# A change to a kernel

A Trainium2 kernel in raw Bass. Each change is traced through the code before it is run; then its result is given, and at the end why.

## The inputs

From the reference program:

~~~python
D_MODEL = 1024
BATCH = 1
SEQ = 4096
DEPTH = 1
DEC_BATCH = 1
DEC_SEQ = 64
PAST_LEN = 4096
CHUNK = 64
RET_HEADS = 4
RET_DK = D_MODEL // 8
RET_DV = D_MODEL // 8
RET_WIDTH = RET_HEADS * RET_DV
ATT_HEAD_DIM = 64
ATT_Q_HEADS = (D_MODEL // 2) // ATT_HEAD_DIM
ATT_KV_HEADS = 2
ATT_GROUP = ATT_Q_HEADS // ATT_KV_HEADS
ATT_WIDTH = ATT_Q_HEADS * ATT_HEAD_DIM
WINDOW = 128
MIX_WIDTH = RET_WIDTH + ATT_WIDTH
IN_WIDTH = (2 * RET_HEADS * RET_DK + RET_HEADS * RET_DV + RET_WIDTH
            + ATT_WIDTH + 2 * ATT_KV_HEADS * ATT_HEAD_DIM + ATT_WIDTH)
ROPE_BASE = 10000.0
NORM_EPS = 1e-6
GN_EPS = 1e-5
kernel_name = "hymba_retention_swa_sink_stream_step"
_drawn_inputs = setup_inputs
def setup_inputs(seed: int = 0) -> dict:
    key = jax.random.key(seed)
    ks = jax.random.split(key, 16)
    f = jnp.float32
    D = D_MODEL
    x_prompt = jax.random.normal(ks[0], (BATCH, SEQ, D), f)
    x_sample = jax.random.normal(ks[1], (DEC_BATCH, DEC_SEQ, D), f)
    c_prompt = jax.random.normal(ks[2], (BATCH, D), f)
    c_sample = jax.random.normal(ks[3], (DEC_BATCH, D), f)
    state_ret = 0.5 * jax.random.normal(ks[4], (DEPTH, DEC_BATCH, RET_HEADS, RET_DK, RET_DV), f)
    cache_k = jax.random.normal(ks[5], (DEPTH, DEC_BATCH, WINDOW, ATT_KV_HEADS, ATT_HEAD_DIM), f)
    cache_v = jax.random.normal(ks[6], (DEPTH, DEC_BATCH, WINDOW, ATT_KV_HEADS, ATT_HEAD_DIM), f)
    norm_g = 1.0 + 0.02 * jax.random.normal(ks[7], (DEPTH, D), f)
    w_ada = 0.5 * jax.random.normal(ks[8], (DEPTH, D, 3 * D), f) * D ** -0.5
    b_ada = 0.01 * jax.random.normal(ks[9], (DEPTH, 3 * D), f)
    w_in = jax.random.normal(ks[10], (DEPTH, D, IN_WIDTH), f) * D ** -0.5
    sink = 0.5 * jax.random.normal(ks[11], (DEPTH, ATT_Q_HEADS), f)
    w_out = jax.random.normal(ks[12], (DEPTH, MIX_WIDTH, D), f) * MIX_WIDTH ** -0.5
    final_g = 1.0 + 0.02 * jax.random.normal(ks[13], (D,), f)
    return {"x_prompt": x_prompt, "x_sample": x_sample, "c_prompt": c_prompt, "c_sample": c_sample,
            "state_ret": state_ret, "cache_k": cache_k, "cache_v": cache_v,
            "norm_g": norm_g, "w_ada": w_ada, "b_ada": b_ada, "w_in": w_in, "sink": sink,
            "w_out": w_out, "final_g": final_g}
def setup_inputs(seed=0):
    import zlib
    import numpy as np
    out = dict(_drawn_inputs(seed))
    spreads = {}
    factors = {'sink': 38.765, 'final_g': 7.524}
    for name, (base, spread) in spreads.items():
        noise = np.random.default_rng([zlib.crc32(name.encode()), seed]).standard_normal(out[name].shape)
        drawn = base * np.exp(spread * noise) if base else spread * noise
        out[name] = __import__('jax').numpy.asarray(drawn.astype(out[name].dtype))
    for name, factor in factors.items():
        out[name] = (out[name] * factor).astype(out[name].dtype)
    return out
~~~

## The kernel

This version passes the check below. Parts that the changes do not touch are left out, as marked.

~~~python
import itertools
from contextlib import ExitStack
import concourse.bass as bass
from concourse import mybir
F32 = mybir.dt.float32
F32R = mybir.dt.float32r
ALU = mybir.AluOpType
ACT = mybir.ActivationFunctionType
P = 128
D = 1024
KC = D // P
SEQ = 4096
NT = SEQ // P
SAMPLE = NT
# ... lines 15 to 28 left out
def build_program(nc, x_prompt, x_sample, c_prompt, c_sample, state_ret, cache_k, cache_v, norm_g, w_ada,
# ... lines 30 to 34 left out
    with ctx:
        def sb(name, shape, dt=F32, where=ctx):
            return where.enter_context(nc.sbuf_tensor(name, shape, dt))
        def sem(name):
            return ctx.enter_context(nc.semaphore(name))
        wh = sb("wh", [P, 4, KC, COLS], F32R)
        wl = sb("wl", [P, 4, KC, COLS], F32R)
        hf = sb("hf", [P, KC, P])
        hh0 = sb("hh0", [P, KC, P], F32R)
        hl0 = sb("hl0", [P, KC, P], F32R)
# ... lines 45 to 61 left out
        stage4 = sb("stage4", [P, 2048], F32, opening)
        opening.close()
        hh1 = sb("hh1", [P, KC, P], F32R, phase_a)
        hl1 = sb("hl1", [P, KC, P], F32R, phase_a)
# ... lines 66 to 93 left out
        c_wide = k_t[:, 0:KC * 32].rearrange("p (k c) -> p k c", k=KC)
        bias_rows = sb("bias_rows", [P, COLS], F32, phase_a)
        phase_a.close()
        wkvh = sb("wkvh", [P, KC, KV], F32R)
        wkvl = sb("wkvl", [P, KC, KV], F32R)
# ... lines 99 to 114 left out
        yh = sb("yh", [P, KC, P], F32R)
        yl = sb("yl", [P, KC, P], F32R)
# ... lines 117 to 130 left out
        sinks = tiny_b[:, 72:80]
        xts = [xt0, xt1]
        hf_flat = hf[:, 0:4, :].rearrange("p k r -> p (k r)")
        hhs, hls = [hh0, hh1], [hl0, hl1]
        stages = [stage01[:, 0], stage01[:, 1], stage23[:, 0], stage23[:, 1], stage4[:, :]]
        bank = [ctx.enter_context(nc.psum_tensor(f"bank{i}", [P, COLS], F32)) for i in range(8)]
        za0, za1, xb0, xb1, qs_b, ky_b, out_b, upd_b = bank
        swap = xb1
        x_banks = (xb0, xb1), (out_b, upd_b)
        qv_b, kg_b, out0_b, out1_b = bank[0:4]
# ... lines 141 to 147 stand in the diff
        w_hi_done, w_lo_done, gate_rows, gate_stored, b_rows_loaded = (
            sem(n) for n in ("w_hi_done", "w_lo_done", "gate_rows", "gate_stored", "b_rows_loaded"))
        x_loaded, rope_loaded, h_stored, yr_stored = (sem(n) for n in ("x_loaded", "rope_loaded", "h_stored", "yr_stored"))
        ssq_done, rstd_mean, rstd_done, xn_done, x_transposed, h_done, hi_done, lo_done = (
            sem(n) for n in ("ssq_done", "rstd_mean", "rstd_done", "xn_done", "x_transposed", "h_done", "hi_done", "lo_done"))
        za_ready = sem("za_ready")
        zq_read, q_done, qt_done, zk_read, k_done, k_transposed, kt_done = (
            sem(n) for n in ("zq_read", "q_done", "qt_done", "zk_read", "k_done", "k_transposed", "kt_done"))
        q_mul, k_mul = sem("q_mul"), sem("k_mul")
        vdec_done, v_done, rg_tanh, rg_done, s_ready, st_done, out_ready, upd_ready, state_done = (
            sem(n) for n in ("vdec_done", "v_done", "rg_tanh", "rg_done", "s_ready", "st_done", "out_ready",
                             "upd_ready", "state_done"))
        gn_stat_done, gn_mv_done, gn_var_done, gn_rstd_done, gn_done, yr_done = (
            sem(n) for n in ("gn_stat_done", "gn_mv_done", "gn_var_done", "gn_rstd_done", "gn_done", "yr_done"))
        state_out, wide_set = sem("state_out"), sem("wide_set")
        rows_cleared, h_front, hi_front, lo_front = sem("rows_cleared"), sem("h_front"), sem("hi_front"), sem("lo_front")
        fixed_loaded, out_tab_loaded, last_yr_loaded, hb_loaded, yr_loaded, cache_loaded, newer_loaded, older_v_loaded, kv_out = (
            sem(n) for n in ("fixed_loaded", "out_tab_loaded", "last_yr_loaded", "hb_loaded", "yr_loaded", "cache_loaded", "newer_loaded",
                             "older_v_loaded", "kv_out"))
        xb_loaded = [sem(f"xb{u}_loaded") for u in range(2)]
        y_stored = [sem(f"y{u}_stored") for u in range(2)]
        b_set, b_split, bh_hi, zb_ready = (sem(n) for n in ("b_set", "b_split", "bh_hi", "zb_ready"))
        kv_done, aq_done, qk_turned, qk_hi, qk_lo, v_shifted, old_turned = (
            sem(n) for n in ("kv_done", "aq_done", "qk_turned", "qk_hi", "qk_lo", "v_shifted", "old_turned"))
        aqk_stored, aqk_loaded, g_stored, g_loaded = (
            sem(n) for n in ("aqk_stored", "aqk_loaded", "g_stored", "g_loaded"))
        p_stored = [sem(f"p{half}_stored") for half in range(2)]
        p_loaded = [sem(f"p{half}_loaded") for half in range(2)]
        sb_ready, max_done, bias_done, sarg_done, exp_done, pt_done, pv_ready = (
            sem(n) for n in ("sb_ready", "max_done", "bias_done", "sarg_done", "exp_done", "pt_done", "pv_ready"))
        ag_tanh, ag_done, den_done, rden_done, gate_scaled, gate_turned, ya_done, ya_hi, ya_lo = (
            sem(n) for n in ("ag_tanh", "ag_done", "den_done", "rden_done", "gate_scaled", "gate_turned", "ya_done",
                             "ya_hi", "ya_lo"))
        yr_turned, first_masked = sem("yr_turned"), sem("first_masked")
        q_stored, q_loaded, q_turned = sem("q_stored"), sem("q_loaded"), sem("q_turned")
        k_stored, k_loaded = sem("k_stored"), sem("k_loaded")
        xn_stored, xp_loaded, x_turned = sem("xn_stored"), sem("xp_loaded"), sem("x_turned")
        yr_hi, yr_split, o0_ready, o1_ready, o0_read, o1_read, x0_added, x1_added = (
            sem(n) for n in ("yr_hi", "yr_split", "o0_ready", "o1_ready", "o0_read", "o1_read", "x0_added", "x1_added"))
        fsq0_done, fsq_done, fsum_done, fmean_done, frstd_done, fin_done = (
            sem(n) for n in ("fsq0_done", "fsq_done", "fsum_done", "fmean_done", "frstd_done", "fin_done"))
        block = ctx.enter_context(nc.Block())
        def wait(eng, s, value):
            if not (isinstance(value, int) and value <= 0):
                eng.wait_ge(s, value)
        def phase_a_over(eng):
            eng.wait_ge(yr_done, SAMPLE + 1)
            eng.wait_ge(yr_stored, 16 * (SAMPLE + 1))
            eng.wait_ge(state_out, 32)
# ... lines 197 to 201 left out
        w_ada_k = w_ada.rearrange("(p k) n -> p k n", k=KC)
        pieces = [("ada", w_ada_k[:, k, 0:2 * D]) for k in range(KC)]
# ... lines 204 to 214 left out
        for n in range(len(pieces)):
            s = n % 4 if n < N_EARLY else n % 2
            if KC + 4 <= n < KC + 8:
                s = (4, 0, 1, 2)[n - KC - 4]
            slot_of.append(s)
            turns[s] += len(pieces[n][1]) if isinstance(pieces[n][1], list) else 1
            turn_of.append(turns[s])
        split_pieces = [n for n, p in enumerate(pieces) if p[0] in ("w", "kv")]
        split_no = {n: i for i, n in enumerate(split_pieces)}
        ada_no = {n: i for i, n in enumerate(n for n, p in enumerate(pieces) if p[0] in ("ada", "gate"))}
        def stage_view(n):
            ap = stages[slot_of[n]]
            if pieces[n][0] == "ada":
                return ap
            width = {"w": COLS, "gate": D, "kv": KV}[pieces[n][0]]
            return ap.rearrange("p (k n) -> p k n", n=width)
# ... lines 231 to 237 stand in the diff
            before = [m for m in range(n) if slot_of[m] == slot_of[n]]
            if before:
                wait_piece_used(eng, before[-1])
            if isinstance(pieces[n][1], list):
                for g, src in enumerate(pieces[n][1]):
                    eng.dma_start(stage_view(n)[g * HD:(g + 1) * HD], src).then_inc(stage_loaded[slot_of[n]], 16)
            else:
                eng.dma_start(stage_view(n), pieces[n][1]).then_inc(stage_loaded[slot_of[n]], 16)
        def arrived(eng, n):
            eng.wait_ge(stage_loaded[slot_of[n]], 16 * turn_of[n])
        def part_of(n, low):
            if pieces[n][0] == "kv":
                return (wkvl if low else wkvh)[:, :, :]
            g, k = pieces[n][2:]
            return (wl if low else wh)[:, g, k:k + 4, :]
        def free_of_phase_a(eng, n):
            if n > N_EARLY:
                eng.wait_ge(za_ready, 4 * SAMPLE + pieces[n][2] + 1)
        def split_hi(act, n):
            arrived(act, n)
            free_of_phase_a(act, n)
# ... lines 259 to 271 stand in the diff
            for t in range(2 * lead):
                slot(t // 2, t % 2)
            with eng.Fori(lead, NT // 2 - 1) as i:
                slot(i, 0)
                slot(i, 1)
            for t in range(NT - 2, last + 1):
                slot(t // 2, t % 2)
        def key_rows(rows):
            return aqk_row[rows, :, P:P + 32]
        def by_blocks(ap):
            return ap.rearrange("p (j e c) -> p e j c", j=4, e=2)
        def blocked(ap):
            return ap.rearrange("p (e j c) -> p e j c", e=2, j=4)
        def h_of(i, t):
            return (yh, yl) if static(i) and t == 1 else (hh0, hl0)
        def y_of(i, t):
            return (hh0, hl0) if static(i) and t == SAMPLE else (yh, yl)
# ... lines 289 to 306 left out
        def static(i):
            return isinstance(i, int)
# ... lines 309 to 311 left out
        def _(sp):
            for c, src in enumerate((c_prompt, c_sample)):
                sp.dma_start(c_in[:, c, :], src.rearrange("b (p k) -> (b p) k", k=KC)).then_inc(c_loaded, 16)
# ... lines 315 to 325 left out
            for n in range(4, FIRST_W + 2):
# ... lines 327 to 329 left out
            for n in range(FIRST_W + 2, FIRST_W + 4):
                load_piece(sp, n)
            sp.wait_ge(h_done, 1)
            sp.wait_ge(h_front, 1)
            sp.dma_start(h_dram[0], hf[:, :, :].rearrange("p k r -> p (k r)")).then_inc(h_stored, 16)
# ... lines 335 to 337 left out
            for n in range(FIRST_W + 4, FIRST_GATE):
                load_piece(sp, n)
            sp.dma_start(decay[:, :], decay_tab).then_inc(decay_loaded, 16)
# ... lines 341 to 345 left out
            def slot(i, u):
                t = 2 * i + u
                if static(i) and t == SAMPLE:
# ... lines 349 to 352 left out
                    sp.dma_start(hf[:, :, :].rearrange("p k r -> p (k r)"), h_dram[0]).then_inc(hb_loaded, 16)
# ... lines 354 to 373 left out
                if not static(i) or t + 1 <= SAMPLE:
                    wait(sp, h_done, t + 2)
                    sp.dma_start(h_dram[t + 1], hf[:, :, :].rearrange("p k r -> p (k r)")).then_inc(h_stored, 16)
                    wait(sp, zk_read, t + 1)
                    sp.dma_start(rope[:, :], rope_tab[t + 1]).then_inc(rope_loaded, 16)
                if static(i) and t == SAMPLE + 1:
                    sp.wait_ge(b_split, 1)
                    sp.dma_start(hf[:, :, :].rearrange("p k r -> p (k r)"), h_dram[1]).then_inc(hb_loaded, 16)
# ... lines 382 to 390 left out
                if static(i) and t < 4:
                    load_piece(sp, FIRST_GATE + t)
# ... lines 393 to 419 left out
            def aqk_out(i, u):
                t = 2 * i + u
                wait(sp, kv_done, t + 1)
# ... lines 423 to 426 left out
                if static(i) and t in (NT - 1, SAMPLE):
                    k_new, v_new = (k_prompt, v_prompt) if t == NT - 1 else (k_sample, v_sample)
                    sp.dma_start(k_new.rearrange("p (b c) -> p b c", b=4), key_rows(slice(0, P))).then_inc(kv_out, 16)
# ... lines 430 to 450 left out
            def slot_b(i, u):
# ... lines 452 to 456 left out
                if not static(i) or 1 <= t < SAMPLE:
                    wait(sp, b_split, t + 1)
                    sp.dma_start(hf[:, :, :].rearrange("p k r -> p (k r)"), h_dram[t + 1]).then_inc(hb_loaded, 16)
                if static(i) and t == SAMPLE:
                    sp.wait_ge(qk_turned, t)
                    sp.dma_start(key_rows(slice(0, HALF)), cache_k[HALF:P, :].rearrange("p (b c) -> p b c", b=4)
# ... lines 463 to 522 left out
        def _(pool):
            nc.gpsimd.memset(c_wide[:, :, :], 0.0).then_inc(wide_set, 1)
            nc.gpsimd.memset(bias_rows[:, :], 0.0).then_inc(rows_cleared, 1)
            nc.gpsimd.memset(neg_half, -0.5)
            nc.gpsimd.memset(norm_eps, NORM_EPS)
            nc.gpsimd.memset(gn_eps, GN_EPS)
            nc.gpsimd.memset(zero, 0.0).then_inc(const_set, 1)
            nc.gpsimd.memset(state[:, :], 0.0).then_inc(const_set, 1)
            def prep(i, u):
                t = 2 * i + u
                wait(pool, ssq_done, t + 1)
                nc.gpsimd.tensor_tensor(meansq, ssq[:, 0:1], norm_eps, ALU.add).then_inc(rstd_mean, 1)
                wait(pool, rstd_mean, t + 1)
                wait(pool, xn_done, t)
# ... lines 537 to 543 stand in the diff
                    wait(pool, gn_done, t - 1)
                    nc.gpsimd.tensor_tensor(gn_var, gn_mv[:, :, 1], gn_eps, ALU.add).then_inc(gn_var_done, 1)
                    wait(pool, gn_var_done, t)
                    nc.gpsimd.tensor_tensor(gn_rstd, gn_var, neg_half[:, 0:4], ALU.pow).then_inc(gn_rstd_done, 1)
                if static(i) and t == NT - 2:
                    pool.wait_ge(xn_done, NT)
# ... lines 550 to 560 stand in the diff
                nc.gpsimd.tensor_tensor(ak[:, 0, :], zero.to_broadcast([P, P]), zero.to_broadcast([P, P]), ALU.add)
            nc.gpsimd.memset(v_prev[:, :], 0.0).then_inc(b_set, 1)
            def slot_b(i, u):
                t = 2 * i + u
                if not static(i) or t >= 3:
                    wait(pool, fsq_done, t - 2)
                    wait(pool, fin_done, t - 3)
                    nc.gpsimd.tensor_tensor(meansq, ssq[:, 0:1], ssq[:, 1:2], ALU.add).then_inc(fsum_done, 1)
                    wait(pool, fsum_done, t - 2)
                    nc.gpsimd.tensor_tensor(meansq, meansq, norm_eps, ALU.add).then_inc(fmean_done, 1)
# ... lines 571 to 581 left out
        def _(act):
# ... lines 583 to 591 left out
            def modulate(i, u, sample=False, chunks=range(KC)):
# ... lines 593 to 600 left out
                if sample:
                    nc.scalar.activation(hf[:, :, 0:HALF], heads(xn[:, :], KC)[:, :, 0:HALF], ACT.Copy)
                for k in chunks:
# ... lines 604 to 608 left out
                    last = nc.scalar.activation(hf[:, k, lo:P], src, ACT.Identity, bias=h_shift[:, k, c:c + 1],
                                                scale=h_scale[:, k, c:c + 1])
                last.then_inc(h_done, 1)
            def split_hb(i, u):
# ... lines 613 to 620 left out
                nc.scalar.activation(h_of(i, t)[0][:, :, :], hf[:, :, :], ACT.Copy).then_inc(bh_hi, 1)
            def slot(i, u):
                t = 2 * i + u
                front = not static(i) or t <= SAMPLE
                back = not static(i) or t >= 1
                nxt = (i + (u + 1) // 2, (u + 1) % 2)
                if not static(i) or t + 1 <= SAMPLE:
                    if not (static(i) and t == 0):
                        square(*nxt)
                    if static(i) and t == 0:
# ... lines 631 to 636 stand in the diff
                    for n in range(B_Q, B_OUT):
                        split_hi(act, n)
                if front:
                    wait(act, vdec_done, t + 1)
                    wait(act, out_ready, t)
                    nc.scalar.activation(v_row[:, :], za0[:, :], ACT.Copy).then_inc(v_done, 1)
                if static(i) and t == SAMPLE + 1:
                    split_hb(0, 0)
                    for n in range(B_OUT, B_OUT_LATE):
                        split_hi(act, n)
                if front:
                    if pe_turns(i, t):
                        wait(act, k_transposed, 2 if t else 1)
                        wait(act, s_ready, t)
                        nc.scalar.activation(k_t[:, :], ky_b[:, :], ACT.Copy).then_inc(kt_done, 1)
                    wait(act, za_ready, 4 * t + 4)
                    wait(act, yr_done, t)
                    nc.scalar.activation(r_gate[:, :], za1[:, :], ACT.Tanh, scale=0.5).then_inc(rg_tanh, 1)
            square(0, 0)
# ... lines 656 to 661 stand in the diff
                split_hi(act, n)
            phase_tiles(act, slot, SAMPLE + 1, lead=3)
            act.wait_ge(out_ready, SAMPLE + 1)
            act.wait_ge(k_done, SAMPLE + 1)
            def softmax(i, u, half):
                t = 2 * i + u
                n = 2 * t + half + 1
                wait(act, bias_done, n)
                wait(act, pt_done, n - 2)
                p_out = p_in[:, half].rearrange("p b (g k c) -> p b g k c", g=2, k=3)
# ... lines 672 to 685 left out
            def kv_rows_out(i, u):
# ... lines 687 to 691 left out
                rows = slice(HALF if static(i) and t == SAMPLE else 0, P)
                nc.scalar.activation(key_rows(rows), kg_b[rows, 0:P].rearrange("p (b c) -> p b c", b=4), ACT.Copy)
                nc.scalar.activation(v_of(i, u)[rows, :], kg_b[rows, P:2 * P], ACT.Copy).then_inc(kv_done, 1)
            def aq_rows_out(i, u):
                t = 2 * i + u
                wait(act, zb_ready, 3 * t + 2)
                for g in range(2):
                    last = nc.scalar.activation(aqk_row[:, 2 * g:2 * g + 2, 0:P].rearrange("p e (j c) -> p e j c", j=4),
                                                by_blocks(qv_b[:, g * KV:(g + 1) * KV]), ACT.Copy)
                last.then_inc(aq_done, 1)
            def gate_tanh(i, u):
# ... lines 703 to 705 left out
                for g in range(2):
                    cols = slice(g * KV, (g + 1) * KV)
                    last = nc.scalar.activation(blocked(a_gates[u][:, cols]), by_blocks(ag_bank(i, t)[:, cols]), ACT.Tanh, scale=0.5)
                last.then_inc(ag_tanh, 1)
            def gated_hi(i, t):
# ... lines 711 to 714 left out
                nc.scalar.activation(y_of(i, t - 2)[0][:, 4:8, :].rearrange("p j (i r) -> p j i r", i=4),
                                     g_t[:, :, :, :].rearrange("p i j r -> p j i r"), ACT.Copy).then_inc(ya_hi, 1)
            def queries_hi(i, u):
# ... lines 718 to 720 left out
                for half in range(2):
                    nc.scalar.activation(pair_of(aq_h, half), queries_f(half), ACT.Copy)
                if static(i) and t == SAMPLE:
                    act.wait_ge(old_turned, 1)
                    nc.scalar.activation(ak_h[:, 0, :], old_keys_t, ACT.Copy)
                nc.scalar.activation(key_slots(ak_h, u).rearrange("p s (i r) -> p s i r", i=4),
                                     aqk_f[:, :, 4, :].unsqueeze(1).to_broadcast([P, 1 + u, 4, 32]),
                                     ACT.Copy).then_inc(qk_hi, 1)
# ... lines 729 to 744 left out
            def slot_b(i, u):
# ... lines 746 to 748 left out
                back = not static(i) or 2 <= t <= SAMPLE + 2
# ... lines 750 to 766 left out
                elif not static(i) or t >= 3:
                    squares_of_row()
                if back:
# ... lines 770 to 772 left out
                elif mid:
# ... lines 774 to 792 left out
        def _(dve):
# ... lines 794 to 801 left out
            V.tensor_scalar(c_silu, c_silu, 0.5, None, ALU.mult).then_inc(c_ready, 1)
            def normalise(i, u):
                t = 2 * i + u
                wait(dve, rstd_done, t + 1)
                V.tensor_scalar(xn[:, :], xt0[:, :], rstd, None, ALU.mult).then_inc(xn_done, 1)
            def turn_x(i, u):
                t = 2 * i + u
                wait(dve, xp_loaded, 4 * 16 * (t - 1))
                V.transpose(xn[:, :], xp[:, :]).then_inc(x_turned, 1)
            def split_h(i, u):
# ... lines 812 to 818 stand in the diff
                t = 2 * i + u
                wait(dve, bh_hi, t + 1)
                V.tensor_tensor(h_of(i, t)[1][:, :, :], hf[:, :, :], h_of(i, t)[0][:, :, :].bitcast(F32),
                                ALU.subtract).then_inc(b_split, 1)
            def decayed_values(t):
                wait(dve, za_ready, 4 * t + 3)
                V.tensor_tensor(heads(v_dec[:, :]), heads(za0[:, :]), vdec.unsqueeze(2).to_broadcast([P, RH, DK]),
                                ALU.mult).then_inc(vdec_done, 1)
            def rotate(t, z, row, zread, mul, done):
                z4 = z[:, :].rearrange("p (h e d) -> p h e d", h=RH, e=2)
# ... lines 829 to 836 left out
            def slot(i, u):
                t = 2 * i + u
                front = not static(i) or t <= SAMPLE
                back = not static(i) or t >= 1
                nxt = (i + (u + 1) // 2, (u + 1) % 2)
                more = not static(i) or t + 1 <= SAMPLE
# ... lines 843 to 846 left out
                if more and not (static(i) and t == 0):
                    normalise(*nxt)
                if back:
                    wait(dve, s_ready, t)
                    wait(dve, out_ready, t - 1)
                    if static(i) and t == 1:
                        dve.wait_ge(decay_loaded, 16)
# ... lines 854 to 865 left out
                if static(i) and t == 0:
                    for n in range(FIRST_W + 4, FIRST_W + 6):
                        split_lo(dve, n)
                if back:
# ... lines 870 to 878 left out
                    for h in range(RH):
                        cols = slice(h * DK, (h + 1) * DK)
# ... lines 881 to 885 left out
                if more and not (static(i) and t == 0):
                    turn_x(*nxt)
                if back:
                    wait(dve, gn_rstd_done, t)
                    wait(dve, yr_stored, 16 * (t - 1))
                    for h in range(RH):
                        cols = slice(h * DK, (h + 1) * DK)
                        last = V.tensor_scalar(r_out[:, cols], out_b[:, cols], gn_mv[:, h, 0:1], gn_rstd[:, h:h + 1],
                                               ALU.subtract, ALU.mult)
                    last.then_inc(gn_done, 1)
                    wait(dve, gn_done, t)
                    wait(dve, rg_done, t)
                    V.scalar_tensor_tensor(r_out[:, :], r_out[:, :], 0.5, r_gate[:, :], ALU.mult, ALU.mult).then_inc(yr_done, 1)
                if front:
                    wait(dve, za_ready, 4 * t + 2)
                    wait(dve, upd_ready, t)
                    wait(dve, q_done, t + 1)
                    rotate(t, za1, k_row, zk_read, k_mul, k_done)
                    if static(i) and t == 0:
                        split_lo(dve, FIRST_W + 6)
                        dve.wait_ge(tab_loaded, 32)
# ... lines 907 to 912 stand in the diff
                    else:
                        wait(dve, q_loaded, 4 * 16 * t)
                        V.transpose(q_t[:, :], q_row[:, :]).then_inc(q_turned, 1)
                        wait(dve, q_turned, t + 1)
# ... lines 917 to 923 stand in the diff
                    for h in range(RH):
                        V.tensor_scalar(state_s[:, h * DK:(h + 1) * DK], state_s[:, h * DK:(h + 1) * DK],
                                        GAMMA[h] ** -HALF, None, ALU.mult)
                if front:
                    if not (static(i) and t == 0):
                        decayed_values(t)
                    if static(i) and t == SAMPLE:
                        for n in range(B_GATE, B_OUT):
                            split_lo(dve, n)
                    wait(dve, rg_tanh, t + 1)
# ... lines 934 to 937 left out
                if static(i) and t == 4:
                    dve.wait_ge(ada_used, KC + 4)
                    dve.wait_ge(b_rows_loaded, 64)
                    for j in range(4):
                        rows = slice(32 * j, 32 * j + 2)
# ... lines 943 to 945 left out
            dve.wait_ge(ada_used, KC)
# ... lines 947 to 960 left out
            last.then_inc(mod_ready, 1)
            dve.wait_ge(mod_ready, 1)
            dve.wait_ge(x_transposed, 1)
            for k in range(KC // 2):
                last = V.tensor_scalar(hf[:, k, :], xb0[:, k * P:(k + 1) * P], h_scale[:, k, 0:1],
                                       h_shift[:, k, 0:1], ALU.mult, ALU.add)
            last.then_inc(h_front, 1)
            front = slice(0, KC // 2)
            dve.wait_ge(h_front, 1)
            V.tensor_copy(hh0[:, front, :], hf[:, front, :]).then_inc(hi_front, 1)
# ... lines 971 to 978 stand in the diff
                split_lo(dve, n)
            normalise(0, 1)
            for n in range(FIRST_W + 2, FIRST_W + 4):
                split_lo(dve, n)
            phase_tiles(dve, slot, SAMPLE + 1, lead=3)
            dve.wait_ge(out_ready, SAMPLE + 1)
            def row_max(i, u, half):
                t = 2 * i + u
                n = 2 * t + half + 1
                wait(dve, sb_ready, n)
                wait(dve, sarg_done, n - 1)
                for g in range(2):
                    if static(i) and t == 0:
                        for outside in (slice(0, P), slice(3 * HALF, 4 * HALF)):
                            V.tensor_scalar(s_banks[2 * half + g][:, outside], s_banks[2 * half + g][:, outside], 0.0, MASKED,
                                            ALU.mult, ALU.add).then_inc(first_masked, 1)
                        dve.wait_ge(first_masked, 4 * half + 2 * g + 2)
                    m = 4 * half + 2 * g
                    last = V.tensor_reduce(s_max[:, m:m + 2], s_banks[2 * half + g][:, 0:6 * HALF].rearrange("p (c k) -> p c k", c=2),
                                           mybir.AxisListType.X, ALU.max)
                last.then_inc(max_done, 1)
                hs = slice(4 * half, 4 * half + 4)
                wait(dve, max_done, n)
                wait(dve, exp_done, n - 2)
                V.scalar_tensor_tensor(s_bias[:, hs], s_max[:, hs], -SCORE_SCALE, neg_sink[:, hs], ALU.mult,
                                       ALU.min).then_inc(bias_done, 1)
                wait(dve, bias_done, n)
                V.tensor_tensor(sink_arg[:, hs], s_bias[:, hs], neg_sink[:, hs], ALU.subtract).then_inc(sarg_done, 1)
# ... lines 1007 to 1012 left out
            def split_yr(i, u):
# ... lines 1014 to 1021 left out
                turned = hf[:, 4:8, :] if static(i) and t == NT - 1 else yr_f
                V.transpose(turned[:, :, :].rearrange("p k r -> p (k r)"),
                            hf_flat if last_one else yr_in[:, :]).then_inc(yr_turned, 1)
                if static(i) and t == NT - 1:
                    row_max(i + 1, 0, 0)
                    row_max(i + 1, 0, 1)
# ... lines 1028 to 1035 left out
                V.tensor_tensor(y_lo[:, 0:4, :], turned[:, :, :], y_hi[:, 0:4, :].bitcast(F32), ALU.subtract).then_inc(yr_split, 1)
# ... lines 1037 to 1044 left out
            def gated_lo(i, t):
# ... lines 1046 to 1048 left out
                V.tensor_tensor(y_lo[:, 4:8, :].rearrange("p j (i r) -> p j i r", i=4), ya,
                                y_hi[:, 4:8, :].rearrange("p j (i r) -> p j i r", i=4).bitcast(F32),
                                ALU.subtract).then_inc(ya_lo, 1)
# ... lines 1052 to 1081 left out
            def queries_lo(i, u):
                t = 2 * i + u
                wait(dve, qk_hi, t + 1)
                for half in range(2):
                    V.tensor_tensor(pair_of(aq_l, half), queries_f(half), pair_of(aq_h, half).bitcast(F32), ALU.subtract)
                if static(i) and t == SAMPLE:
                    dve.wait_ge(old_turned, 1)
                    V.tensor_tensor(ak_l[:, 0, :], old_keys_t, ak_h[:, 0, :].bitcast(F32), ALU.subtract)
                V.tensor_tensor(key_slots(ak_l, u).rearrange("p s (i r) -> p s i r", i=4),
                                aqk_f[:, :, 4, :].unsqueeze(1).to_broadcast([P, 1 + u, 4, 32]),
                                key_slots(ak_h, u).rearrange("p s (i r) -> p s i r", i=4).bitcast(F32),
                                ALU.subtract).then_inc(qk_lo, 1)
# ... lines 1094 to 1116 left out
            def first_tiles():
# ... lines 1118 to 1122 left out
                last.then_inc(const_set, 1)
                dve.wait_ge(const_set, 3)
                split_hb(1, 0)
                gate_of(0, 1)
                row_max(0, 0, 0)
                row_max(0, 0, 1)
                split_yr(0, 0)
                turn_queries(1)
                scale_gate(1, 1)
                queries_lo(0, 1)
# ... lines 1133 to 1140 stand in the diff
                scale_gate(2, 0)
                gate_of(1, 0)
                split_hb(1, 1)
                queries_lo(1, 0)
                dve.wait_ge(out_tab_loaded, 32)
                first_out(1, 0)
                second_out(1, 0)
                turn_p(0, 1, 0)
                turn_p(0, 1, 1)
                turn_gate(2, 0)
            def slot_b(i, u):
# ... lines 1152 to 1154 left out
                back = not static(i) or 2 <= t <= SAMPLE + 2
# ... lines 1156 to 1161 left out
                if back:
                    gated(i, t)
                if mid and not (static(i) and t == SAMPLE + 1):
                    row_max(*prev, 0)
                    row_max(*prev, 1)
                if back:
# ... lines 1168 to 1173 left out
                if back and not (static(i) and t - 2 >= NT - 1):
# ... lines 1175 to 1196 left out
                if back:
# ... lines 1198 to 1209 left out
        def _(pe):
            mm = nc.tensor.matmul
            def dense(out, xh, xl, weights, part=(0, 1, 2), chunks=range(KC), first=True, last=True):
# ... lines 1213 to 1222 left out
            def transpose_x(t):
                pe.wait_ge(xn_done, t + 1)
                for k in range(KC):
# ... lines 1226 to 1230 left out
            for k in range(KC):
# ... lines 1232 to 1234 left out
                for j in range(4):
                    last = mm(out_b[32 * j:32 * j + 32, :], c_wide[:, k, :], stages[slot_of[k]][:, j * COLS:(j + 1) * COLS],
                              start=k == 0, stop=k == KC - 1, tile_position=(0, 32 * j))
# ... lines 1238 to 1242 left out
            def dense_first(out, g):
                if g == 0:
                    pe.wait_ge(w_hi_done, 1)
                    pe.wait_ge(hi_front, 1)
                    dense(out, hh0, hl0, group(0), part=(0,), chunks=range(4), last=False)
                    pe.wait_ge(lo_front, 1)
                    dense(out, hh0, hl0, group(0), part=(2,), chunks=range(4), first=False, last=False)
                    pe.wait_ge(w_hi_done, 2)
                    pe.wait_ge(hi_done, 1)
                    dense(out, hh0, hl0, group(0), part=(0,), chunks=range(4, 8), first=False, last=False)
# ... lines 1253 to 1266 stand in the diff
                wait(pe, b_split, t + 1)
# ... lines 1268 to 1275 stand in the diff
            def slot(i, u):
                t = 2 * i + u
                front = not static(i) or t <= SAMPLE
                back = not static(i) or t >= 1
                first = static(i) and t == 0
                h_hi, h_lo = hhs[u], hls[u]
                if front:
                    if first:
                        dense_first(za0[:, :], 0).then_inc(za_ready, 1)
                    else:
                        wait(pe, lo_done, t + 1)
                        wait(pe, v_done, t)
                        dense(za0[:, :], h_hi, h_lo, group(0)).then_inc(za_ready, 1)
                if back:
# ... lines 1290 to 1292 left out
                    for h in range(RH):
                        c = slice(h * DK, (h + 1) * DK)
# ... lines 1295 to 1298 left out
                    for h in range(RH):
                        c = slice(h * DK, (h + 1) * DK)
# ... lines 1301 to 1304 left out
                    for h in range(RH):
                        c = slice(h * DK, (h + 1) * DK)
# ... lines 1307 to 1310 left out
                if static(i) and t == SAMPLE + 1:
                    dense_kv(0, 0)
                    pe.wait_ge(w_lo_done, split_no[B_GATE - 1] + 1)
                    pe.wait_ge(v_done, SAMPLE + 1)
                    dense(qv_b[:, :], hh0, hl0, group(0)).then_inc(zb_ready, 1)
                    pe.wait_ge(w_lo_done, split_no[B_OUT - 1] + 1)
                    dense(ag_bank(0, 0)[:, :], hh0, hl0, group(1)).then_inc(zb_ready, 1)
                if first:
                    transpose_x(1)
                if front:
# ... lines 1321 to 1325 left out
                    if pe_turns(i, t):
                        wait(pe, q_done, t + 1)
                        wait(pe, st_done, t)
                        for h in range(RH):
                            c = slice(h * DK, (h + 1) * DK)
# ... lines 1331 to 1337 left out
                if front:
                    wait(pe, zk_read, t + 1)
                    early, late = ((0, 2), (1,)) if first else ((0, 1), (2,))
                    if first:
                        pe.wait_ge(w_hi_done, 8)
                    dense(za1[:, :], h_hi, h_lo, group(3), part=early, last=False)
                    if pe_turns(i, t):
                        wait(pe, k_done, t + 1)
                        for h in range(RH):
                            c = slice(h * DK, (h + 1) * DK)
                            last = nc.tensor.transpose(ky_b[:, c], k_row[:, c], ident[:, :])
# ... lines 1349 to 1355 stand in the diff
                        n = FIRST_GATE + s
                        arrived(pe, n)
                        for kk in range(2):
                            for j in range(4):
                                last = mm(xb0[32 * j:32 * j + 2, 0:KV], c_silu[:, 2 * s + kk, :],
                                          stage_view(n)[:, kk, j * KV:(j + 1) * KV], start=s == 0 and kk == 0,
                                          stop=s == 3 and kk == 1, tile_position=(0, 32 * j))
                        last.then_inc(ada_used, 1)
            phase_tiles(pe, slot, SAMPLE + 1, lead=3)
            def scores(i, u):
                t = 2 * i + u
                if static(i) and t == 0:
                    pe.wait_ge(b_set, 2)
                wait(pe, qk_hi, t + 1)
                wait(pe, qk_lo, t + 1)
                for half in range(2):
                    wait(pe, exp_done, 2 * (t - 1) + half + 1)
                    for c in range(2):
                        for n, (q, k) in enumerate(((aq_h, ak_h), (aq_h, ak_l), (aq_l, ak_h))):
                            for g in range(2):
                                rows = slice(g * HD, (g + 1) * HD)
                                last = mm(s_banks[2 * half + g][:, c * 3 * HALF:(c + 1) * 3 * HALF],
                                          q[rows, 2 * half + c, :],
                                          window(k, rows, u, c), start=n == 0, stop=n == 2, tile_position=(g * HD, 0))
                    last.then_inc(sb_ready, 1)
            def weigh(i, u):
# ... lines 1382 to 1387 left out
                wait(pe, kv_done, t + 1)
# ... lines 1389 to 1393 left out
                for c in range(2):
                    v = newer if c else v_prev
                    for g in range(2):
                        cols = slice(g * HD, (g + 1) * HD)
                        mm(weighed(i, t, c)[cols, :], v[:, cols], p_t[:, :, g, 2 * c, :], start=True, stop=False,
                           tile_position=(0, g * HD))
                for g in range(2):
                    cols = slice(g * HD, (g + 1) * HD)
                    for c in range(2):
                        rows = slice(c * HALF, (c + 1) * HALF)
                        v = v_prev if c else newer
                        last = mm(weighed(i, t, c)[cols, :], v[rows, cols], p_t[rows, :, g, 1, :], start=False, stop=True,
                                  tile_position=(c * HALF, g * HD))
                last.then_inc(pv_ready, 1)
            def first_tiles():
                dense_kv(0, 1)
                pe.wait_ge(aq_done, 1)
                dense(qv_b[:, :], *h_of(0, 1), group(0)).then_inc(zb_ready, 1)
                dense(ag_bank(0, 1)[:, :], *h_of(0, 1), group(1)).then_inc(zb_ready, 1)
                scores(0, 0)
# ... lines 1414 to 1425 stand in the diff
                weigh(0, 0)
                pe.wait_ge(ya_done, 1)
                dense(kg_b[:, :], *h_of(1, 2), group(1)).then_inc(zb_ready, 1)
                pe.wait_ge(ya_hi, 1)
                pe.wait_ge(ya_lo, 1)
                dense(out0_b[:, :], *y, group(2), chunks=range(4, 8), first=False).then_inc(o0_ready, 1)
                dense(out1_b[:, :], *y, group(3), chunks=range(4, 8), first=False).then_inc(o1_ready, 1)
                dense_kv(1, 1)
                weigh(0, 1)
            def slot_b(i, u):
# ... lines 1436 to 1438 left out
                back = not static(i) or 2 <= t <= SAMPLE + 2
# ... lines 1440 to 1444 left out
                if mid and not (static(i) and t == SAMPLE + 1):
                    scores(*prev)
                if front:
# ... lines 1448 to 1452 left out
                    wait(pe, kv_done, t + 1)
                    dense(kg_b[:, :], *h_of(i, t), group(1)).then_inc(zb_ready, 1)
                if back:
                    y = y_of(i, t - 2)
                    wait(pe, yr_split, t - 1)
                    if not (static(i) and t > SAMPLE):
# ... lines 1459 to 1463 left out
                        if static(i) and t == SAMPLE:
                            dense(out1_b[:, :], *y, group(3), part=(0, 1), last=False)
                            scores(i, u)
# ... lines 1467 to 1532 left out
~~~

## The check

Each version is built for the chip and then run in the instruction-level simulator with its race detector on. The run must end, and the outputs must be finite and agree with the reference within bounds. A version can fail by a data race, a semaphore race, a deadlock, NaN or inf, wrong values, a read of memory that it has not written, or a refusal by the build. The simulator fills memory that was never written with NaN and refuses most reads of bytes that still belong to an earlier tile. The race detector takes semaphore waits and drains, with what follows from them, as order. Queue order serves between TensorE's matmuls and transposes, except in the row-tile case below; on another engine it does not order a compute instruction's write after an earlier compute instruction's read, whatever the distance. It also counts as data races, when nothing orders them, two engines on one PSUM bank and 32-partition quadrant, reads included; two matmuls from different row tiles of one tiling mode into one bank and quadrant; and two Pool instructions in which different Q7 cores both read or both write the same 16 partitions, the cores being counted from each operand's start partition. A wait on an engine's compute instruction covers its earlier compute instructions. Most reads of SBUF or PSUM bytes last written under another tensor's name are refused, padding included.

## Change 1, to the kernel above

~~~diff
--- before.py
+++ after.py
@@ -141,7 +141,7 @@
         s_banks = bank[4:8]
         c_loaded, mod_loaded, tab_loaded, state_loaded = (sem(n) for n in ("c_loaded", "mod_loaded", "tab_loaded", "state_loaded"))
         stage_loaded = [sem(f"stage{n}_loaded") for n in range(5)]
-        w_rest_done, decay_loaded = sem("w_rest_done"), sem("decay_loaded")
+        decay_loaded = sem("decay_loaded")
         c_tanh, c_ready, const_set, ada_used, mod_rows_out, mod_transposed, mod_ready = (
             sem(n) for n in ("c_tanh", "c_ready", "const_set", "ada_used", "mod_rows_out",
                              "mod_transposed", "mod_ready"))
@@ -231,7 +231,6 @@
         def wait_piece_used(eng, n):
             if n in split_no:
                 eng.wait_ge(w_lo_done, split_no[n] + 1)
-                eng.wait_ge(w_rest_done, min(split_no[n] + 1, 8))
             else:
                 eng.wait_ge(ada_used, ada_no[n] + 1)
         def load_piece(eng, n):
@@ -259,13 +258,8 @@
             nc.scalar.activation(part_of(n, False), stage_view(n), ACT.Copy).then_inc(w_hi_done, 1)
         def split_lo(dve, n):
             dve.wait_ge(w_hi_done, split_no[n] + 1)
-            own = slice(0, 3) if n < FIRST_GATE else slice(None)
-            nc.vector.tensor_tensor(part_of(n, True)[:, own, :], stage_view(n)[:, own, :], part_of(n, False)[:, own, :].bitcast(F32),
+            nc.vector.tensor_tensor(part_of(n, True), stage_view(n), part_of(n, False).bitcast(F32),
                                     ALU.subtract).then_inc(w_lo_done, 1)
-        def split_rest(pool, n):
-            pool.wait_ge(w_hi_done, split_no[n] + 1)
-            nc.gpsimd.tensor_tensor(part_of(n, True)[:, 3:4, :], stage_view(n)[:, 3:4, :], part_of(n, False)[:, 3:4, :].bitcast(F32),
-                                    ALU.subtract).then_inc(w_rest_done, 1)
         FIRST_W, FIRST_GATE = KC, KC + 8
         B_KV, B_Q, B_GATE, B_OUT, B_OUT_LATE = N_EARLY, N_EARLY + 1, N_EARLY + 3, N_EARLY + 5, N_EARLY + 7
         def phase_tiles(eng, slot, last, lead=1):
@@ -537,7 +531,7 @@
                 nc.gpsimd.tensor_tensor(rstd, meansq, neg_half[:, 0:1], ALU.pow).then_inc(rstd_done, 1)
             def slot(i, u):
                 t = 2 * i + u
-                if not static(i) or 1 <= t < SAMPLE:
+                if not static(i) or t + 1 <= SAMPLE:
                     prep(i + (u + 1) // 2, (u + 1) % 2)
                 if not static(i) or t >= 1:
                     wait(pool, gn_mv_done, t)
@@ -550,11 +544,6 @@
                     nc.gpsimd.memset(xt0[0:HALF, :], 0.0).then_inc(b_set, 1)
             pool.wait_ge(const_set, 2)
             prep(0, 0)
-            for n in range(FIRST_W, FIRST_W + 2):
-                split_rest(pool, n)
-            prep(0, 1)
-            for n in range(FIRST_W + 2, FIRST_GATE):
-                split_rest(pool, n)
             phase_tiles(pool, slot, SAMPLE + 1, lead=3)
             pool.wait_ge(out_ready, SAMPLE + 1)
             for ak in (ak_h, ak_l):
@@ -631,6 +620,10 @@
                         for n in range(FIRST_W + 4, FIRST_GATE):
                             split_hi(act, n)
                     modulate(*nxt, sample=static(i) and t + 1 == SAMPLE)
+                    if static(i) and t == 0:
+                        act.wait_ge(h_done, 2)
+                        wait_piece_used(act, FIRST_W + 4)
+                        nc.scalar.activation(hh1[:, :, :], hf[:, :, :], ACT.Copy).then_inc(hi_done, 1)
                 if static(i) and t == NT - 2:
                     split_hi(act, B_KV)
                 if static(i) and t == SAMPLE:
@@ -656,6 +649,8 @@
             split_hi(act, FIRST_W)
             act.wait_ge(mod_ready, 1)
             modulate(0, 0, chunks=range(KC // 2, KC))
+            act.wait_ge(h_done, 1)
+            nc.scalar.activation(hh0[:, KC // 2:KC, :], hf[:, KC // 2:KC, :], ACT.Copy).then_inc(hi_done, 1)
             split_hi(act, FIRST_W + 1)
             square(0, 1)
             for n in range(FIRST_W + 2, FIRST_W + 4):
@@ -812,7 +807,8 @@
                 t = 2 * i + u
                 wait(dve, h_done, t + 1)
                 wait(dve, za_ready, 4 * (t - 1))
-                V.tensor_copy(hhs[u][:, :, :], hf[:, :, :]).then_inc(hi_done, 1)
+                if not (static(i) and t == 1):
+                    V.tensor_copy(hhs[u][:, :, :], hf[:, :, :]).then_inc(hi_done, 1)
                 wait(dve, hi_done, t + 1)
                 V.tensor_tensor(hls[u][:, :, :], hf[:, :, :], hhs[u][:, :, :].bitcast(F32), ALU.subtract).then_inc(lo_done, 1)
             def split_hb(i, u):
@@ -907,6 +903,8 @@
                         decayed_values(0)
                         split_lo(dve, FIRST_W + 7)
                     wait(dve, out_ready, t)
+                    if static(i) and t == 0:
+                        split_h(0, 1)
                     if pe_turns(i, t):
                         wait(dve, q_turned, t + 1)
                         V.tensor_tensor(q_t[:, :], qs_b[:, :], qdec[:, :], ALU.mult).then_inc(qt_done, 1)
@@ -917,7 +915,7 @@
                         V.tensor_tensor(q_t[:, :], q_t[:, :], qdec[:, :], ALU.mult).then_inc(qt_done, 1)
                 if static(i) and t == NT - 2:
                     split_lo(dve, B_KV)
-                if more:
+                if more and not (static(i) and t == 0):
                     split_h(*nxt)
                 if static(i) and t == 0:
                     dve.wait_ge(state_loaded, 16)
@@ -971,8 +969,6 @@
             dve.wait_ge(hi_front, 1)
             V.tensor_tensor(hl0[:, front, :], hf[:, front, :], hh0[:, front, :].bitcast(F32), ALU.subtract).then_inc(lo_front, 1)
             back = slice(KC // 2, KC)
-            dve.wait_ge(h_done, 1)
-            V.tensor_copy(hh0[:, back, :], hf[:, back, :]).then_inc(hi_done, 1)
             dve.wait_ge(hi_done, 1)
             V.tensor_tensor(hl0[:, back, :], hf[:, back, :], hh0[:, back, :].bitcast(F32), ALU.subtract).then_inc(lo_done, 1)
             for n in range(FIRST_W, FIRST_W + 2):
@@ -1133,8 +1129,8 @@
                 turn_p(0, 0, 0)
                 row_max(0, 1, 0)
                 turn_p(0, 0, 1)
+                row_max(0, 1, 1)
                 turn_gate(1, 1)
-                row_max(0, 1, 1)
                 gated(1, 2)
                 gated_lo(1, 2)
                 turn_queries(2)
@@ -1253,14 +1249,12 @@
                     pe.wait_ge(lo_done, 1)
                     dense(out, hh0, hl0, group(0), part=(2,), chunks=range(4, 8), first=False, last=False)
                     pe.wait_ge(w_lo_done, 2)
-                    pe.wait_ge(w_rest_done, 2)
                     return dense(out, hh0, hl0, group(0), part=(1,), first=False)
                 pe.wait_ge(w_hi_done, 2 * g + 2)
                 dense(out, hh0, hl0, group(g), part=(0,), last=False)
                 pe.wait_ge(lo_done, 1)
                 dense(out, hh0, hl0, group(g), part=(2,), first=False, last=False)
                 pe.wait_ge(w_lo_done, 2 * g + 2)
-                pe.wait_ge(w_rest_done, 2 * g + 2)
                 return dense(out, hh0, hl0, group(g), part=(1,), first=False)
             def dense_kv(i, u):
                 t = 2 * i + u
@@ -1268,8 +1262,8 @@
                 if static(i) and t == 0:
                     pe.wait_ge(w_lo_done, split_no[B_KV] + 1)
                     pe.wait_ge(rg_done, SAMPLE + 1)
-                elif static(i) and t == 2:
-                    pe.wait_ge(kv_done, 2)
+                elif static(i) and t in (1, 2):
+                    pe.wait_ge(kv_done, t)
                 else:
                     wait(pe, ag_done, t)
                 dense(kg_b[:, 0:KV], *h_of(i, t), (wkvh, wkvl)).then_inc(zb_ready, 1)
@@ -1349,7 +1343,6 @@
                         last.then_inc(k_transposed, 1)
                     if first:
                         pe.wait_ge(w_lo_done, 8)
-                        pe.wait_ge(w_rest_done, 8)
                     dense(za1[:, :], h_hi, h_lo, group(3), part=late, first=False).then_inc(za_ready, 1)
                 if static(i) and t == 4:
                     for s in range(4):
@@ -1414,12 +1407,12 @@
                 dense_kv(1, 0)
                 pe.wait_ge(aq_done, 2)
                 dense(qv_b[:, :], *h_of(1, 2), group(0)).then_inc(zb_ready, 1)
-                scores(0, 1)
                 y = y_of(1, 0)
                 pe.wait_ge(w_lo_done, len(split_pieces))
                 pe.wait_ge(yr_split, 1)
                 pe.wait_ge(ag_done, 2)
                 dense(out0_b[:, :], *y, group(2), chunks=range(4), last=False)
+                scores(0, 1)
                 dense(out1_b[:, :], *y, group(3), chunks=range(4), last=False)
                 pe.wait_ge(aq_done, 3)
                 pe.wait_ge(kv_done, 3)
~~~

### Trace

1. The diff, in order.
- `w_rest_done` is deleted, and with it its wait in `wait_piece_used`.
- `split_lo` covers all chunks of `wl`/`wkvl` on Vector; `split_rest` on Pool goes.
- Pool: `prep(0, 1)` moves from before the tiles into slot 0.
- ACT, slot 0: new copy `hf`→`hh1` with `hi_done`, after `h_done` 2 and `wait_piece_used(act, FIRST_W + 4)`.
- ACT, before the tiles: new copy of the back half `hf`→`hh0`, with `hi_done`.
- Vector: `split_h` skips its copy for t=1; `split_h(0, 1)` moves ahead of the `q_t` work; the opening copy of `hh0`'s back half goes.
- Vector, phase B: `row_max(0, 1, 1)` precedes `turn_gate(1, 1)`.
- PE: `w_rest_done` waits go; `dense_kv` at t=1 waits `kv_done` 1 instead of `ag_done` 1; `scores(0, 1)` follows the first half of `out0_b`.

2. Are the widened splits legal and complete? For a "w" piece, `part_of` is `[:, g, k:k + 4, :]`, and `stage_view` is `p (k n)` with n=512, so both are [128, 4, 512]. For "kv" both are 8 by 256. Both inputs are SBUF at partition 0, so no quadrants differ. Chunk 3 of each early piece is now written by the instruction that increments `w_lo_done`. PE still waits `w_lo_done` 2, 2g+2 and 8; stage reuse still waits `split_no[n] + 1`. Every former reader of the Pool part has a matching `w_lo_done` wait.

3. Does Pool lose an order that `split_rest` supplied? In prep, `meansq` of tile 1 is written while the pow of tile 0 may still read it; Pool's queue does not order that write. Formerly `w_hi_done` 2 came between. Now `wait(pool, ssq_done, t + 1)` = 2 stands in front. ACT issues `square(0, 1)` after `modulate(0, 0, ...)` and after the new `act.wait_ge(h_done, 1)`. It also follows `act.wait_ge(mod_ready, 1)`.
The back-half modulate consumes tile 0's transposes, whose PE source begins `pe.wait_ge(xn_done, t + 1)`, and xn_done 1 follows `wait(dve, rstd_done, t + 1)`. The wait inside modulate is in left-out lines, but that read must be ordered after those transposes. The pow is therefore finished. `rstd` itself is guarded by `wait(pool, xn_done, t)`.

4. Trip counts of prep: the old condition gave t=1..31 plus an explicit tile 1; the new `t + 1 <= SAMPLE` gives t=0..31, preparing tiles 1..32. Each is prepared once. Vector's `normalise(0, 1)`, before its tiles, needs `rstd_done` 2. Pool reaches it as the first work of slot 0, with `ssq_done` 2 from ACT's pre-tile `square(0, 1)`. No cycle there.

5. The `hh0` back half. ACT modulate increments `h_done` to 1, ACT waits 1, copies, and increments `hi_done` to 1. Vector wrote only the front, with `hi_front`. Vector waits `hi_done` 1 before subtracting, and PE waits `hi_done` 1 before chunks 4..7. The wait covers ACT's earlier modulate, so Vector's read of `hf` is ordered as well. Copying fp32 to an F32R tensor by Copy is a legal ScalarE instruction.

6. `hi_done` now has two incrementing engines. Values 1 and 2 come from ACT. Vector's first own increment, value 3, is in `split_h(1, 0)`, after `split_h(0, 1)` executed `wait(dve, hi_done, t + 1)` = 2. So no wait can be met by the wrong increment.

7. `hh1`, `hl1` reuse bytes released by `opening.close()`. Stage4 is 2048*4 = 8192 bytes; `hh1` plus `hl1` is 2*4096 = 8192. Slot 4 holds only piece 12, from `(4, 0, 1, 2)[n - KC - 4]`. Could ACT overwrite it while Vector reads? `wait_piece_used` gives `w_lo_done` >= 5, as split_no[12] = 4, and that is Vector's split of piece 12. ACT's own earlier read of stage4 is covered transitively, since that split waited `w_hi_done` 5. Vector's `hl1` write follows `hi_done` 2, which follows `w_lo_done` 5, so even Vector's own earlier read is ordered. Other tensors that may stand in `opening` are in left-out lines.

8. Slot 0 for deadlock. ACT issues splits 12..15, modulate(0, 1), then waits `w_lo_done` 5. Vector issues splits 12 and 13 early in slot 0, needing only `w_hi_done` 5 and 6. Vector's `split_h(0, 1)` needs `hi_done` 2, placed after its split 15 and `decayed_values(0)`. PE's transposes of tile 1 follow `dense_first(za0, 0)`, which needs `lo_done` 1 and `w_lo_done` 2, both from before the tiles. PE's remaining slot 0 needs `w_hi_done` 8 and `w_lo_done` 8, already issued ahead of the new waits. ACT's `v_row` copy comes after, needing `vdec_done` 1, which Vector issued before split_h. The chain closes without a loop.

9. `hf` after tile 1: the next modulate on ACT overwrites it while ACT's copy and Vector's subtraction read it. The subtraction increments `lo_done` 2 after `hi_done` 2, so the `lo_done` wait which overwriting `hf` already required covers both readers. That wait's own line is left out. PE at t=1 reads `hh1`/`hl1` behind `wait(pe, lo_done, t + 1)` = 2, which covers ACT's copy too.

10. `dense_kv(0, 1)` now waits `kv_done` 1. It writes bank 1, columns 0..255. ACT's copies of tile 0 end with `kv_done`, so those reads are over. Could tile 0's gate be in bank 1? `dense_kv(0, 0)` is followed by `dense(ag_bank(0, 0)...)` with no `kv_done` wait, so a gate there would have destroyed the keys; it lies elsewhere. The same holds for `ag_bank(0, 1)`. Are the two gates in different banks? If not, the lost `ag_done` 1 was their only order, since `aq_done` 1 precedes the gate's tanh. The definition of `ag_bank` is left out. `pe.wait_ge(ag_done, 2)` before both out banks fits one gate per out bank, but does not prove it. This stays an open risk, without a printed fault.

11. `scores(0, 1)` after `out0_b`. PE must first pass all `w_lo_done`, `yr_split` 1 and `ag_done` 2. Vector's list issues `gate_of(0, 1)` and `split_yr(0, 0)` before `queries_lo(0, 1)` and `row_max(0, 1, 0)`. Because Vector blocks in that order, the ACT steps feeding them cannot depend on tile 1's scores. Where the late output pieces are split is left out; no split is printed between `queries_lo(0, 1)` and `row_max(0, 1, 0)`. `out0_b` is bank 2 and scores use banks 4 to 7, so the open accumulation is not cleared: the Trainium skill's PSUM page confines `first_mm` clearing to the written bank.

12. `row_max(0, 1, 1)` earlier: n=4 needs `sb_ready` 4, `sarg_done` 3, `exp_done` 2. PE's scores half 1 also needs only `exp_done` 2, from softmax of tile 0. None needs `turn_gate(1, 1)`, whose input follows the earlier `scale_gate(1, 1)`. `s_max` columns 4..7 are free since `bias_done` 2 was waited. No cycle or overwrite appears.

13. Weighing: no printed line yields a fault. The riskiest new access is ACT's write of `hh1` over stage4, closed by `wait_piece_used(act, FIRST_W + 4)`. The residual doubt is a data race on the gate bank in step 10, then a hang from step 11. The forecast is that the version passes.

Verdict before the run: it passes the check (chance of passing: 77 in 100).

### Result

The version passed the check.

## Why change 1 passed

A near version failed with a data race:

~~~text
RaceCondition: Single-core race (core 0)
WRITE(hh1) without proper synchronization with prior op READ(stage4) which is DVE instruction #27, but this WRITE is only synchronized with DVE instructions through #22.
Prior Instruction I-2318 : DVE TensorTensor wait:S[w_hi_done]>=5 out=[dt.float32r@wl_set+8192:[[16384, 128], [1, 2048]]] in=[dt.float32@stage4_set:[[2048, 128], [1, 2048]], dt.float32@wh_set+8192:[[16384, 128], [1, 2048]]] op=AluOpType.subtract  update:S[w_lo_done]++1
[cut]
~~~

From that version to this one:

~~~diff
--- before.py
+++ after.py
@@ -623,4 +623,5 @@
                     if static(i) and t == 0:
                         act.wait_ge(h_done, 2)
+                        wait_piece_used(act, FIRST_W + 4)
                         nc.scalar.activation(hh1[:, :, :], hf[:, :, :], ACT.Copy).then_inc(hi_done, 1)
                 if static(i) and t == NT - 2:
~~~

The place most easily broken is the new copy on ACT, `nc.scalar.activation(hh1[:, :, :], hf[:, :, :], ACT.Copy)`. `hh1` is allocated after `opening.close()`, and the message shows that its bytes overlap `stage4`. That buffer holds piece `FIRST_W + 4`, which Vector reads in `split_lo`. In the kernel before the change Vector itself filled `hh1`, in `split_h`, behind `wait(dve, za_ready, 4 * (t - 1))`, which is empty at t=1; its order after the stage4 read came from Vector's own later waits. On ACT nothing else supplies that order: `act.wait_ge(h_done, 2)` counts ACT's own increments.

The near version lacks only `wait_piece_used(act, FIRST_W + 4)`. Its message names exactly this pair: WRITE(hh1) against READ(stage4) by I-2318, a TensorTensor waiting `w_hi_done` >= 5, DVE instruction #27, while the write is ordered only through #22. With the line, `split_no` of that piece is 4, so ACT waits `w_lo_done` >= 5, the increment of that very subtract.

The rule, a cross-engine write after a read needs a semaphore wait, comes from the message and the check's description. The wait did not hang: Vector issues that split in slot 0, and `split_lo` itself waits only for `w_hi_done` 5, which ACT has already issued; some of Vector's lines ahead of the split are left out.

On a chip. No chip run of this version is shown, and a pass in the simulator leaves that open.

The trace in hindsight. Step 7 decided it: it identified `hh1` over stage4, piece 12, and `w_lo_done` >= 5, the very pair in the near version's message. Step 8 rightly closed the matching hang. Steps 3, 8 and 9 partly rested on left-out lines (modulate's wait, Vector's lines ahead of split 12 in slot 0, and the guard on `hf`), step 10 on the unprinted `ag_bank`, and step 11 on where the late output pieces are split. The pass settles the last two doubts for the simulator: no race on the gate banks and no deadlock before `scores(0, 1)`.

To carry over. When a write into reused memory moves to another engine, find the last reader of the bytes' earlier owner and check that the new engine waits on that reader's own increment or on one that covers it, such as that of a later compute instruction on the reader's engine; a wait on the writing engine's own semaphore does not supply it.
